# A change to a kernel

A Trainium2 kernel in raw Bass. Each change is traced through the code before it is run; then its result is given, and at the end why.

## The inputs

From the reference program:

~~~python
D_MODEL = 1024
BATCH = 1
SEQ = 256
DEPTH = 2
DEC_BATCH = 8
DEC_SEQ = 8
PAST_LEN = 2048
PAGE_SIZE = 128
N_META = 16
MIX_WIDTH = D_MODEL
POOL_WIDTH = MIX_WIDTH // 2
CONV_WIDTH = MIX_WIDTH - POOL_WIDTH
POOL_WINDOWS = (2, 4, 8, 16)
N_POOL_GROUPS = len(POOL_WINDOWS)
POOL_GROUP = POOL_WIDTH // N_POOL_GROUPS
POOL_BUF = max(POOL_WINDOWS) - 1
CONV_KERNEL = 31
CONV_BUF = CONV_KERNEL - 1
IN_COLS = POOL_WIDTH + 2 * CONV_WIDTH
D_FF = ((8 * D_MODEL // 3 + 255) // 256) * 256
N_EXPERTS = 8
TOP_K = 2
EXPERT_FF = 7 * D_MODEL // 2
N_DENSE = (DEPTH + 1) // 2
N_MOE = DEPTH // 2
RMS_EPS = 1e-6
LN_EPS = 1e-5
kernel_name = 'hybrid_pool_conformer_conv_decoder_step'
_drawn_inputs = setup_inputs
def setup_inputs(seed: int = 0) -> dict:
    key = jax.random.key(seed)
    ks = jax.random.split(key, 24)
    f32 = jnp.float32
    def nrm(k, shape, scale):
        return jax.random.normal(k, shape, f32) * scale
    return {
        'x_prompt': nrm(ks[0], (BATCH, SEQ, D_MODEL), 1.0),
        'x_sample': nrm(ks[1], (DEC_BATCH, DEC_SEQ, D_MODEL), 1.0),
        'state_pool': nrm(ks[2], (DEPTH, DEC_BATCH, POOL_BUF, POOL_WIDTH), 1.0),
        'state_conv': nrm(ks[3], (DEPTH, DEC_BATCH, CONV_BUF, CONV_WIDTH), 0.5),
        'meta_tokens': nrm(ks[4], (N_META, D_MODEL), 1.0),
        'norm1_g': 1.0 + nrm(ks[5], (DEPTH, D_MODEL), 0.02),
        'w_in': nrm(ks[6], (DEPTH, D_MODEL, IN_COLS), D_MODEL ** -0.5),
        'pool_w': nrm(ks[7], (DEPTH, N_POOL_GROUPS, POOL_GROUP, POOL_GROUP), POOL_GROUP ** -0.5),
        'pool_scale': 1.0 + nrm(ks[8], (DEPTH, POOL_WIDTH), 0.02),
        'conv_dw_w': nrm(ks[9], (DEPTH, CONV_KERNEL, CONV_WIDTH), CONV_KERNEL ** -0.5),
        'conv_dw_b': nrm(ks[10], (DEPTH, CONV_WIDTH), 0.02),
        'conv_ln_g': 1.0 + nrm(ks[11], (DEPTH, CONV_WIDTH), 0.02),
        'conv_ln_b': nrm(ks[12], (DEPTH, CONV_WIDTH), 0.02),
        'conv_pw_w': nrm(ks[13], (DEPTH, CONV_WIDTH, CONV_WIDTH), CONV_WIDTH ** -0.5),
        'w_out': nrm(ks[14], (DEPTH, MIX_WIDTH, D_MODEL), MIX_WIDTH ** -0.5),
        'norm2_g': 1.0 + nrm(ks[15], (DEPTH, D_MODEL), 0.02),
        'ffn_w_gate': nrm(ks[16], (N_DENSE, D_MODEL, D_FF), D_MODEL ** -0.5),
        'ffn_w_up': nrm(ks[17], (N_DENSE, D_MODEL, D_FF), D_MODEL ** -0.5),
        'ffn_w_down': nrm(ks[18], (N_DENSE, D_FF, D_MODEL), D_FF ** -0.5),
        'router_w': nrm(ks[19], (N_MOE, D_MODEL, N_EXPERTS), D_MODEL ** -0.5),
        'moe_w_gate': nrm(ks[20], (N_MOE, N_EXPERTS, D_MODEL, EXPERT_FF), D_MODEL ** -0.5),
        'moe_w_up': nrm(ks[21], (N_MOE, N_EXPERTS, D_MODEL, EXPERT_FF), D_MODEL ** -0.5),
        'moe_w_down': nrm(ks[22], (N_MOE, N_EXPERTS, EXPERT_FF, D_MODEL), EXPERT_FF ** -0.5),
        'final_norm_g': 1.0 + nrm(ks[23], (D_MODEL,), 0.02),
    }
def setup_inputs(seed=0):
    import zlib
    import numpy as np
    out = dict(_drawn_inputs(seed))
    spreads = {}
    factors = {}
    for name, (base, spread) in spreads.items():
        noise = np.random.default_rng([zlib.crc32(name.encode()), seed]).standard_normal(out[name].shape)
        drawn = base * np.exp(spread * noise) if base else spread * noise
        out[name] = jnp.asarray(drawn.astype(out[name].dtype))
    for name, factor in factors.items():
        out[name] = (out[name] * factor).astype(out[name].dtype)
    return out
~~~

## The kernel

This version passes the check below. Parts that the changes do not touch are left out, as marked.

~~~python
from contextlib import ExitStack
import concourse.bass as bass
from concourse import mybir
F32 = mybir.dt.float32
F32R = mybir.dt.float32r
I32 = mybir.dt.int32
U32 = mybir.dt.uint32
ALU = mybir.AluOpType
ACT = mybir.ActivationFunctionType
AX = mybir.AxisListType
ds = bass.ds
P = 128
MM_BANKS = 6
RAW = 6
SPLIT = 3
SLOT = 2048
RSQRT_SEED = float(0x5F3759DF)
def hybrid_trunk(nc, x_prompt, x_sample, state_pool, state_conv, meta_tokens, norm1_g, w_in, pool_w,
# ... lines 19 to 21 left out
    D = x_prompt.shape[2]
    SEQ, META = x_prompt.shape[1], meta_tokens.shape[0]
    DB, DS = x_sample.shape[0], x_sample.shape[1]
    L = w_in.shape[0]
# ... lines 26 to 28 left out
    TAPS = conv_dw_w.shape[1]
# ... lines 30 to 32 left out
    KD = D // P
    TP = META + SEQ
    T = TP + DB * DS
    TT = T // 3
    KC = CW // P
    NG = PW // P
    NFT = FF // P
    WINDOWS = [2 << g for g in range(NG)]
    assert (L, KD, KC, NG, T % 3) == (2, 8, 4, 4, 0) and TT <= P
    PSEG, CSEG = PB + TP, CB + TP
    PS1, CS1 = PB + DS, CB + DS
    PEXT, CEXT = PSEG + DB * PS1, CSEG + DB * CS1
    HB = DB // 2
    WIN_ORDER = [2, 4, 3, 5, 1, 0]
    POOL_ORDER = (2, 3, 0, 1)
# ... lines 48 to 54 stand in the diff
    W_AT, D_AT = (0, 1, 2, 5, 6, 11), (3, 4, 7, 8, 9, 10)
    S_POOL_W, S_PW, S_OUT = 12, 13, 14
    ACT_DIAG = (0, 1, 4, 5)
    MIX_SLOTS = 12 + N_DIAG
    DOWN_PARTS = [[6, 6, 5, 5], [6, 6, 5, 5], [8, 8, 6], [8, 8, 6]]
    FFN_BASE = MIX_SLOTS
# ... lines 61 to 63 left out
    MOE_BASE = MIX_BASE[1] + MIX_SLOTS
# ... lines 65 to 74 left out
    def turn_slot(j):
        return gate_slot(1) if j == 0 else down_slot(j - 1)
    HALF_DONE = (5, KD - 1)
    STATE_AFTER = 3
    GROUP = {}
# ... lines 80 to 86 stand in the diff
        plan(*[("win", l, 2 * WIN_ORDER[2] + i) for i in (0, 1)], ("conv", l, PE_TILES[0]))
        plan(*[("win", l, 2 * s + i) for s in WIN_ORDER[3:5] for i in (0, 1)])
        plan(*[("conv", l, c) for c in PE_TILES[1:]])
        plan(*[("win", l, g) for g in POOL_ORDER[2:]], *[("pool", l, g) for g in POOL_ORDER[:2]])
        plan(*[("pw", l, m) for m in range(KC)], *[("pool", l, g) for g in POOL_ORDER[2:]])
        for m in range(KD):
            plan(("wout", l, m))
            if l == 1 and m == STATE_AFTER:
                plan(*[("state", l, i) for i in range(5)])
            if l == 1 and m in HALF_DONE:
                plan(*[("htok", t, HALF_DONE.index(m)) for t in range(3)])
        if l == 0:
            plan(*[("state", l, i) for i in range(5)])
            plan(*[("gu", u, i) for u in range(FF // 256) for i in range(4)])
            plan(*[("down", m) for m in range(KD)])
    N_GROUPS = len(GROUP)
    xg = nc.dram_tensor("xg", (CHUNKS * P, D), F32, kind="Internal").ap()
    obuf = nc.dram_tensor("obuf", ((CHUNKS + 1) * P, D), F32, kind="Internal").ap()
    last_row = nc.dram_tensor("last_row", (T,), F32, kind="Internal").ap()
    xg_chunks = xg.rearrange("(c p) d -> c p d", p=P)
    obuf_chunks = obuf.rearrange("(c p) d -> c p d", p=P)
    with ExitStack() as ctx:
        def sem(name):
            return ctx.enter_context(nc.semaphore(name))
        def sb(name, shape, dt=F32, at=ctx):
            return at.enter_context(nc.sbuf_tensor(name, shape, dt))
        raw = sb("raw", [P, RAW, SLOT])
        w_hi = sb("w_hi", [P, SPLIT, SLOT], F32R)
        w_lo = sb("w_lo", [P, SPLIT, SLOT], F32R)
        h = sb("h", [P, KD, T])
        ident = sb("ident", [P, P])
        ones = sb("ones", [P, P])
        before = sb("before", [P, P])
# ... lines 120 to 123 left out
        params = sb("params", [P, 64 + L * KC * TAPS])
# ... lines 125 to 127 left out
        NG1, NG2, PSC, DWB, LNG, LNB = (0, KD), (16, KD), (32, NG), (40, KC), (48, KC), (56, KC)
# ... lines 129 to 137 left out
        x_hi = sb("x_hi", [P, KD, T], F32R, dense)
        x_lo = sb("x_lo", [P, KD, T], F32R, dense)
# ... lines 140 to 162 left out
        x_tok = sb("x_tok", [TT, 3, D], F32, first)
        par_rows = sb("par_rows", [64, P], F32, first)
# ... lines 165 to 194 left out
        row = sb("row", [TT, 3, 2], F32, moe)
# ... lines 196 to 206 left out
        sel_t = sb("sel_t", [P, T], F32R, moe)
# ... lines 208 to 221 left out
        ps = ctx.enter_context(nc.psum_tensor("ps", [P, 8, 512], F32))
        SUM_BANK, TOKEN_SUMS = ps[:, 6, 0:T], ps[0:TT, 7, 0:3]
        TAP_BANK, N_TAPS = ps[:, 6, 0:L * KC * TAPS], L * KC * TAPS
        G_, U_, T_, X0, X1 = (ps[:, i, :] for i in (0, 1, 2, 5, 6))
        D_ = ps[:, 3:5, :]
        LAST_BANKS = [ps[:, i, :] for i in (0, 1, 2, 5, 6, 7)]
        landed = [sem(f"landed{i}") for i in range(RAW)]
# ... lines 229 to 235 stand in the diff
        z_scaled, tanh_done, v_done = sem("z_scaled"), sem("tanh_done"), sem("v_done")
        pooled, pooled_hi, pooled_lo = sem("pooled"), sem("pooled_hi"), sem("pooled_lo")
        m_hi_done = sem("m_hi_done")
        e_hi_done, e_lo_done, y_ready = sem("e_hi_done"), sem("e_lo_done"), sem("y_ready")
        tap_hi_done, tap_lo_done = sem("tap_hi_done"), sem("tap_lo_done")
        diag_hi_act, diag_hi_dve = sem("diag_hi_act"), sem("diag_hi_dve")
        diag_lo_done, factors_done = sem("diag_lo_done"), sem("factors_done")
        ln_centred, ln_sq = sem("ln_centred"), sem("ln_sq")
        ln_scaled, ln_act, ln_lo = sem("ln_scaled"), sem("ln_act"), sem("ln_lo")
# ... lines 245 to 250 stand in the diff
        f_ready, f_hi_done, f_lo_done = sem("f_ready"), sem("f_hi_done"), sem("f_lo_done")
        state_stored = sem("state_stored")
        gb_landed, hn_sq = sem("gb_landed"), sem("hn_sq")
        rwg_done, logits_done, hot_done, ranks_done = sem("rwg_done"), sem("logits_done"), sem("hot_done"), sem("ranks_done")
# ... lines 255 to 270 left out
        def h_group(i, k):
            return GROUP[[("x", k), ("wout", 0, k), ("down", k)][i]] + 1
# ... lines 273 to 281 left out
        PIECES = token_pieces()
        SRC = {"meta": meta_tokens, "prompt": x_prompt[0], "sample": x_sample.rearrange("a b d -> (a b) d")}
# ... lines 284 to 326 left out
        def pooled_at(g):
            k, hi, lo = (4 + g, x_hi, x_lo) if g in POOL_ORDER[2:] else (g - 2, m_hi, m_lo)
# ... lines 329 to 379 left out
        def split_hi_dense(act, n):
            r, hi, lo = parts(n, slot_size(n))
            if is_diag(n):
                act.wait_ge(hi_done, n)
                act.sem_inc(hi_done, 1)
# ... lines 385 to 398 left out
            act.wait_ge(landed[n % RAW], loads(n))
            if n >= SPLIT:
                wait_used_dense(act, n - SPLIT)
            nc.scalar.activation(hi, r, ACT.Copy).then_inc(hi_done, 1)
        def split_lo_dense(dve, n):
            r, hi, lo = parts(n, slot_size(n))
            if is_diag(n):
                dve.wait_ge(lo_done, n)
                dve.sem_inc(lo_done, 1)
                l, k = DIAG[n]
                if k not in ACT_DIAG:
# ... lines 410 to 412 left out
                    nc.vector.tensor_tensor(
                        hi.rearrange("p (k n) -> p k n", k=taps), ident[:].unsqueeze(1).broadcast_to([P, taps, P]),
# ... lines 415 to 417 left out
            dve.wait_ge(hi_done, n + 1)
            nc.vector.tensor_tensor(lo, r, hi.bitcast(F32), ALU.subtract).then_inc(lo_done, 1)
        def split_hi_pass(act, p, i):
            n = MOE_BASE + i
            r, hi, _ = parts(n)
            act.wait_ge(landed[n % RAW], p * (16 * ES // RAW) + loads(n))
            wait_used_pass(act, p, i - SPLIT)
            nc.scalar.activation(hi, r, ACT.Copy).then_inc(hi_done, 1)
        def split_lo_pass(dve, p, i):
            r, hi, lo = parts(MOE_BASE + i)
            dve.wait_ge(hi_done, p * ES + (MOE_BASE + i + 1))
            nc.vector.tensor_tensor(lo, r, hi.bitcast(F32), ALU.subtract).then_inc(lo_done, 1)
        block = ctx.enter_context(nc.Block())
        @block.sync
# ... lines 432 to 445 stand in the diff
                    for dst in ([xg_chunks[c]] if c < CHUNKS else []) + [obuf_chunks[c]]:
                        sp.dma_start(dst.rearrange("p (k n) -> p k n", k=KD),
                                     ones[:].unsqueeze(1).broadcast_to([P, KD, P])).then_inc(filled, 16)
            def load_expert(p, e):
                for j in range(NJ):
# ... lines 451 to 454 left out
                    for i, w, half, jj in todo:
# ... lines 456 to 458 left out
                        if w is moe_w_down:
                            src = we[:, (4 * jj + 2 * half) * P:(4 * jj + 2 * half + 2) * P, :]
                            src = src.rearrange("a (k p) n -> p (a k) n", p=P)
                            dst = raw_slot(n).rearrange("p (k n) -> p k n", k=2)
                        else:
                            src = we[:, 4 * half * P:4 * (half + 1) * P, 512 * jj:512 * (jj + 1)]
                            src = src.rearrange("a (k p) n -> p (a k) n", p=P)
                            dst = raw_slot(n).rearrange("p (k n) -> p k n", k=4)
                        sp.dma_start(dst, src).then_inc(landed[n % RAW], 16)
                        if i == gate_slot(2):
                            sp.wait_ge(x_rows, 1)
                            sp.wait_ge(gather_done, p * 2 + 2)
                            sp.dma_start(xs[:], xg_chunks[ds(p + 1, 1)].rearrange("a p d -> p (a d)")
                                         ).then_inc(x_in, 16)
                        if i == gate_slot(3):
                            sp.wait_ge(o_done, p * 2 + 2)
                            sp.dma_start(obuf_chunks[ds(p, 1)].rearrange("a p d -> p (a d)"), o[:]
                                         ).then_inc(o_stored, 16)
            sp.wait_ge(filled, 16 * (2 * CHUNKS + 1))
            with sp.Fori(0, NE) as p:
                load_expert(p, p)
            sp.wait_ge(extra_done, 1)
# ... lines 481 to 487 left out
            sp.wait_ge(o_stored, n_pass * 16 + 16)
            sp.sem_inc(o_early, 1)
            n_out = 0
            for t, r, m, name, row in PIECES:
                if name != "meta":
                    sp.wait_ge(fin_out, t + 1)
                    sp.dma_start(DST[name][row:row + m, :], yt[r:r + m, t, :]).then_inc(stored, 16)
                    n_out += 1
            sp.wait_ge(stored, 16 * n_out)
            sp.wait_ge(state_stored, 16 * 5 * L)
        @block.gpsimd
        def _(pool):
# ... lines 500 to 518 left out
            def squares(i):
                if i > 1:
                    pool.wait_ge(sums_done, SUMS[("norm", i - 1)] + 1)
                for k in range(KD):
                    pool.wait_ge(evac, h_group(i, k))
# ... lines 524 to 529 left out
            def mixer_layer(l):
                if l == 0:
                    pool.wait_ge(landed[0], 16)
                pool.dma_start(state_io[:, 0, :], state_pool[l].rearrange("b r d -> (b r) d")
                               ).then_inc(past_landed, 16)
                for i in (0, 1):
                    pool.dma_start(state_io[:, 1 + i, :],
                                   state_conv[l, HB * i:HB * (i + 1)].rearrange("b r d -> (b r) d")
                                   ).then_inc(past_landed, 16)
                if l:
                    squares(2 * l)
                else:
                    pool.wait_ge(evac, GROUP[("x", KD - 1)] + 1)
                    pool.wait_ge(taps_read, 1)
# ... lines 544 to 546 left out
                for g in POOL_ORDER:
                    pool.wait_ge(evac, GROUP[("win", l, g)] + 1)
                    src, shift = pool_ext[:, g, :], 1
                    for s in range(g + 1):
                        dst = win_sum[:, s % 2, :]
                        lo = 2 * shift - 1
                        link(nc.gpsimd.tensor_tensor(dst[:, lo:PEXT], src[:, lo:PEXT],
                                                     src[:, lo - shift:PEXT - shift], ALU.add))
                        src, shift = dst, 2 * shift
                    mean, win = win_sum[:, (g + 1) % 2, :], WINDOWS[g]
# ... lines 557 to 575 left out
                else:
                    pool.wait_ge(mm_done, GROUP[("pool", 1, POOL_ORDER[-1])] + 1)
# ... lines 578 to 580 left out
                for i, (dst, rows) in enumerate(state_dsts(l)):
                    pool.wait_ge(evac, GROUP[("state", l, i)] + 1)
                    pool.dma_start(dst, state_io[0:rows, i, :]).then_inc(state_stored, 16)
# ... lines 584 to 643 left out
            pool.dma_start(last_bc, last_row.rearrange("(a t) -> a t", a=1).broadcast_to([P, T])).then_inc(last_landed, 16)
# ... lines 645 to 660 left out
        def gu_bank(uu, x):
            return ps[:, (GU0 + 4 * uu + x) % MM_BANKS, 0:T]
        def split_hi_gu(act, i, s):
            r, hi, _ = parts(FFN_BASE + s)
            act.wait_ge(landed[(FFN_BASE + s) % RAW], i * 16 + loads(FFN_BASE + s))
            act.wait_ge(mm_done, i * 12 + (GU0 + 2 * (s - SPLIT + 1)))
            nc.scalar.activation(hi, r, ACT.Copy).then_inc(hi_done, 1)
        def split_lo_gu(dve, i, s):
            r, hi, lo = parts(FFN_BASE + s)
            dve.wait_ge(hi_done, i * 6 + (FFN_BASE + s + 1))
            nc.vector.tensor_tensor(lo, r, hi.bitcast(F32), ALU.subtract).then_inc(lo_done, 1)
        @block.scalar
        def _(act):
            split_to, split_at = splitter(act, split_hi_dense)
            step = [0]
            for (at, n), w in ((NG1, norm1_g), (NG2, norm2_g), (PSC, pool_scale), (DWB, conv_dw_b),
                               (LNG, conv_ln_g), (LNB, conv_ln_b)):
                act.dma_start(par_rows[at:at + L * n, :], w.rearrange("l (k p) -> (l k) p", p=P)
                              ).then_inc(par_landed, 16)
            act.dma_start(dw_rows[:], conv_dw_w.rearrange("l t c -> t l c")).then_inc(taps_landed, 16)
            def x_hi_parts(i, l, which, ks=range(KD)):
                for k in ks:
                    if k == 0:
                        act.wait_ge(evac, max(h_group(i, 0), GROUP[("params",)] + 1))
                    act.wait_ge(evac, h_group(i, k))
                    nc.scalar.activation(x_hi[:, k, :], h[:, k, :], ACT.Copy, scale=col(l, which, k)
                                         ).then_inc(x_hi_done, 1)
# ... lines 688 to 694 stand in the diff
                        nc.scalar.activation(flat, x_tok[:, t, :], ACT.Square, accum_out=nt[0:TT, t, 3:4]
                                             ).then_inc(x_sq_done, 1)
                    act.dma_start(rw[:], router_w[0].rearrange("(k p) e -> p k e", p=P)).then_inc(rw_landed, 16)
                    act.wait_ge(taps_read, 1)
                    nc.scalar.activation(tap_hi[:], params[:, 64:], ACT.Copy).then_inc(tap_hi_done, 1)
                split_to(b + W_AT[2])
                split_to(b + D_AT[0])
                def gated(half):
                    for i in (0, 1):
                        c = 2 * half + i
# ... lines 705 to 708 left out
                    for q, c in enumerate(PE_TILES):
                        if c // 2 == half:
                            act.wait_ge(v_done, 8 * l + 2 * c + 1)
                            nc.scalar.activation(e_hi[:, q, :], conv_ext[:, c, 0:CSEG], ACT.Copy
                                                 ).then_inc(e_hi_done, 1)
                gated(0)
                split_to(b + D_AT[2])
                gated(1)
                def pooled_high(g):
                    q = POOL_ORDER.index(g)
                    act.wait_ge(pooled, NG * l + q + 1)
                    nc.scalar.activation(pooled_at(g)[0], y_pool[:, g, :], ACT.Copy).then_inc(pooled_hi, 1)
                def m_high(name, k, scale):
                    act.wait_ge(mm_done, GROUP[name] + 1)
# ... lines 723 to 726 left out
                split_to(b + D_AT[5])
                pooled_high(POOL_ORDER[1])
                split_to(b + S_PW)
# ... lines 730 to 732 left out
                for c in range(KC):
# ... lines 734 to 738 left out
                    if c == 0:
                        act.wait_ge(mm_done, GROUP[("win", l, 2 * WIN_ORDER[-1] + 1)] + 1)
                    nc.scalar.activation(x_hi[:, c, :], z[:, c, :], ACT.Copy).then_inc(ln_act, 1)
                for g in POOL_ORDER[:2]:
                    m_high(("pool", l, g), g, col(l, PSC, g))
                split_to(b + S_OUT)
# ... lines 745 to 748 left out
                    m_high(("pw", l, m), NG + m, 1.0)
                for g in POOL_ORDER[2:]:
                    m_high(("pool", l, g), g, col(l, PSC, g))
                for s in range(4):
# ... lines 753 to 759 stand in the diff
                split(2 * uu + 2)
                for x in (0, 1):
                    act.wait_ge(gate_scaled, u * 2 + (x + 1))
                    nc.scalar.activation(gs[:, x, :], gs[:, x, :], ACT.Silu).then_inc(silu_done, 1)
                split(2 * uu + 3)
                for x in (0, 1):
                    act.wait_ge(f_ready, u * 2 + (x + 1))
                    nc.scalar.activation(f_hi[:, ds(u * 2 + x, 1), :], us[:, x:x + 1, :], ACT.Copy
# ... lines 768 to 771 left out
            split_at[0] = FFN_BASE + 6 * LOOPS + 2
            for uu in range(FU - 3 * LOOPS):
                gate_up(LOOPS, uu, lambda s: split_to(FFN_BASE + 6 * LOOPS + s))
            n = DOWN_BASE
            for c, ks in enumerate(DOWN_PARTS):
                for _ in ks:
                    split_to(n + 2)
                    n += 1
                x_hi_parts(2, 1, NG1, (2 * c, 2 * c + 1))
# ... lines 781 to 787 left out
            token_squares(og[:, 0], [(t, 0) for t in range(3)], lambda t, i: act.wait_ge(evac, GROUP[("htok", t, 0)] + 1), hn_sq)
            act.wait_ge(evac, GROUP[("htok", 0, 1)])
            for t in range(3):
                act.wait_ge(mm_done, GROUP[("htok", t, 1)] + 1)
                nc.scalar.activation(yt[:, t, 512:1024], ps[0:TT, GROUP[("htok", t, 1)] % MM_BANKS, :], ACT.Copy
                                     ).then_inc(evac, 1)
            token_squares(og[:, 0], [(t, 1) for t in range(3)], lambda t, i: act.wait_ge(evac, GROUP[("htok", t, 1)] + 1), hn_sq)
            act.wait_ge(gap_done, 1)
            for t in range(3):
                act.wait_ge(hn_done, 3 + t + 1)
                nc.scalar.activation(hs[:, t, :], hn[:, t, :], ACT.Copy, scale=nt[0:TT, t, 1:2]).then_inc(hn_scaled, 1)
# ... lines 799 to 804 left out
            def out_copy(p):
                act.wait_ge(d_done, p + 1)
                act.wait_ge(o_stored, p * 16 + 16)
                for i in (0, 1):
                    nc.scalar.activation(o[:, 512 * i:512 * (i + 1)], D_[:, i, :], ACT.Copy).then_inc(o_done, 1)
# ... lines 810 to 840 left out
            for i in (0, 1):
                nc.scalar.activation(o_hi[:, 512 * i:512 * (i + 1)], D_[:, i, :], ACT.Copy).then_inc(o_hi_done, 1)
# ... lines 843 to 845 left out
        def _(dve):
            split_to, split_at = splitter(dve, split_lo_dense)
# ... lines 848 to 852 left out
            def bank(name):
                return ps[:, GROUP[name] % MM_BANKS, :]
            def made(name):
                dve.wait_ge(mm_done, GROUP[name] + 1)
# ... lines 857 to 868 left out
            def rstd_by_token(name, n, eps):
# ... lines 870 to 877 left out
                nc.vector.tensor_tensor(spread_in.rearrange("p (t n) -> p t n", t=3),
                                        ident[0:TT, 0:TT].unsqueeze(1).broadcast_to([TT, 3, TT]),
                                        nt[0:TT, :, 1:2].broadcast_to([TT, 3, TT]), ALU.mult
                                        ).then_inc(factors_done, 1)
            def x_lo_parts(i, l, which, ks=range(KD)):
                for k in ks:
                    dve.wait_ge(x_hi_done, KD * i + k + 1)
# ... lines 885 to 897 stand in the diff
                    nc.vector.tensor_copy(state_io[0:rows, i, :], bank(("state", l, i))[0:rows, :]).then_inc(evac, 1)
            def mixer_layer(l):
                b = MIX_BASE[l]
                def conv_prompt(c, taps):
                    src, dst = conv_ext[:, c], y[:, c, 0:TP]
                    for j in taps:
                        if j == (PE_TAPS[-1] if c == PE_TILES[-1] else 0):
                            link(nc.vector.tensor_scalar(dst, src[:, j:j + TP], tap(l, c, j), col(l, DWB, c),
                                                         ALU.mult, ALU.add))
                        else:
                            link(nc.vector.scalar_tensor_tensor(dst, src[:, j:j + TP], tap(l, c, j), dst,
                                                                ALU.mult, ALU.add))
                def conv_samples(c):
                    at = 64 + (l * KC + c) * TAPS
                    taps = params[:, at:at + TAPS].unsqueeze(1).unsqueeze(1).broadcast_to([P, HB, DS, TAPS])
                    prod_s = z[:].rearrange("p k t -> p (k t)")[:, 0:HB * DS * TAPS].rearrange(
                        "p (b t j) -> p b t j", b=HB, t=DS)
                    for i in (0, 1):
                        past = samples(conv_ext[:, c, CSEG:CEXT])[:, HB * i:HB * (i + 1), :]
                        windows = bass.AP(past.tensor, past.offset, [*past.ap[0:2], [1, DS], [1, TAPS]])
                        link(nc.vector.tensor_tensor(prod_s, windows, taps, ALU.mult))
# ... lines 919 to 926 stand in the diff
                    link(nc.vector.tensor_copy(params[:, 64:], TAP_BANK))
                    dve.sem_inc(taps_read, 1)
                    rstd_by_token(("norm", 0), D, 1e-6)
                split_to(b + 2)
                if l == 0:
                    dve.wait_ge(tap_hi_done, 1)
                    nc.vector.tensor_tensor(tap_lo[:], params[:, 64:], tap_hi[:].bitcast(F32), ALU.subtract
# ... lines 934 to 936 left out
                split_to(b + 3)
# ... lines 938 to 940 left out
                def value(half):
                    for i in (0, 1):
                        g = ("win", l, 2 * WIN_ORDER[2 * half] + i)
                        made(g)
                        nc.vector.scalar_tensor_tensor(z[:, i, :], bank(g)[:, 0:T], 0.5, rstd[:], ALU.mult, ALU.mult
                                                       ).then_inc(evac, 1)
                def gate(half):
                    for i in (0, 1):
                        g = ("win", l, 2 * WIN_ORDER[2 * half + 1] + i)
                        made(g)
                        link(nc.vector.tensor_tensor(z[:, 2 + i, :], bank(g)[:, 0:T], rstd[:], ALU.mult))
                        dve.sem_inc(z_scaled, 1)
                        dve.sem_inc(evac, 1)
                def gated(half):
# ... lines 955 to 962 left out
                    dve.wait_ge(v_done, 8 * l + 4 * (half + 1))
                    for q, c in enumerate(PE_TILES):
                        if c // 2 == half:
                            dve.wait_ge(e_hi_done, len(PE_TILES) * l + q + 1)
                            nc.vector.tensor_tensor(e_lo[:, q, :], conv_ext[:, c, 0:CSEG], e_hi[:, q, :].bitcast(F32),
                                                    ALU.subtract).then_inc(e_lo_done, 1)
# ... lines 969 to 974 left out
                ).then_inc(evac, 1)
                for i in (0, 1):
# ... lines 977 to 980 left out
                    ).then_inc(evac, 1)
                dve.wait_ge(ext_zero, l + 1)
                gated(0)
                dve.wait_ge(evac, GROUP[("past_conv", l, 1)] + 1)
# ... lines 985 to 990 left out
                def pool_in(s, i):
                    g = 2 * WIN_ORDER[s] + i
                    made(("win", l, g))
                    link(nc.vector.tensor_tensor(pool_ext[:, g, PB:PSEG], bank(("win", l, g))[:, 0:TP],
                                                 rstd[:, 0:TP], ALU.mult))
                    nc.vector.tensor_tensor(samples(pool_ext[:, g, PSEG:PEXT])[:, :, PB:PS1],
                                            samples(bank(("win", l, g))[:, TP:T]), samples(rstd[:, TP:T]),
                                            ALU.mult).then_inc(evac, 1)
                def conv_from_pe(c):
# ... lines 1000 to 1005 left out
                    dve.sem_inc(evac, 1)
# ... lines 1007 to 1020 left out
                def pooled_low(g):
                    hi, lo = pooled_at(g)
                    dve.wait_ge(pooled_hi, NG * l + POOL_ORDER.index(g) + 1)
                    nc.vector.tensor_tensor(lo, y_pool[:, g, :], hi.bitcast(F32), ALU.subtract).then_inc(pooled_lo, 1)
                def m_low(name, k, scale=None):
                    dve.wait_ge(m_hi_done, KD * l + M_ORDER.index(k) + 1)
                    src, hi = bank(name)[:, 0:T], m_hi[:, k, :].bitcast(F32)
                    ins = (nc.vector.tensor_tensor(m_lo[:, k, :], src, hi, ALU.subtract) if scale is None else
                           nc.vector.scalar_tensor_tensor(m_lo[:, k, :], src, scale, hi, ALU.mult, ALU.subtract))
                    ins.then_inc(evac, 1)
# ... lines 1031 to 1073 left out
                for s in range(4):
                    for i in (0, 1):
                        m = 2 * s + i
                        made(("wout", l, m))
                        nc.vector.tensor_tensor(h[:, m, :], h[:, m, :], bank(("wout", l, m))[:, 0:T], ALU.add
                                                ).then_inc(evac, 1)
                    if l == 1 and m == STATE_AFTER:
                        copy_states(1)
                    if l == 1 and m == HALF_DONE[0]:
                        for t in range(3):
                            made(("htok", t, 0))
                            nc.vector.tensor_copy(yt[:, t, 0:512], bank(("htok", t, 0))[0:TT, :]).then_inc(evac, 1)
                        dve.wait_ge(gb_landed, 32)
                        for t in range(3):
                            dve.wait_ge(evac, GROUP[("htok", t, 0)] + 1)
# ... lines 1089 to 1103 left out
            def gate_up(i, uu, split):
                u = i * 3 + uu
                split(2 * uu + 2)
                for x in (0, 1):
                    dve.wait_ge(mm_done, u * 4 + (GU0 + x + 1))
                    nc.vector.tensor_tensor(gs[:, x, :], gu_bank(uu, x), rstd[:], ALU.mult).then_inc(gate_scaled, 1)
                dve.wait_ge(gate_scaled, u * 2 + 2)
                dve.sem_inc(evac, 2)
                split(2 * uu + 3)
                for x in (0, 1):
                    dve.wait_ge(mm_done, u * 4 + (GU0 + x + 3))
                    nc.vector.tensor_tensor(us[:, x, :], gu_bank(uu, 2 + x), rstd[:], ALU.mult).then_inc(evac, 1)
                dve.wait_ge(evac, u * 4 + (GU0 + 4))
# ... lines 1117 to 1131 left out
            for c, ks in enumerate(DOWN_PARTS):
# ... lines 1133 to 1137 left out
                for i in (0, 1):
# ... lines 1139 to 1141 left out
                    nc.vector.tensor_tensor(hh, hh, bank(name)[:, 0:T], ALU.add).then_inc(evac, 1)
# ... lines 1143 to 1166 left out
            for t in range(3):
                dve.wait_ge(evac, GROUP[("htok", t, 1)] + 1)
# ... lines 1169 to 1185 left out
            dve.wait_ge(evac, N_GROUPS)
# ... lines 1187 to 1206 left out
            nc.vector.tensor_copy(row_i[:], row[:]).then_inc(rows_done, 1)
# ... lines 1208 to 1221 left out
            def gathered_lo(p):
                for i, x in enumerate((X0, X1)):
                    dve.wait_ge(xg_hi_done, p * 2 + (i + 1))
                    nc.vector.tensor_tensor(xg_lo[:, 4 * i:4 * i + 4, :], x.rearrange("p (k s) -> p k s", k=4),
                                            xg_hi[:, 4 * i:4 * i + 4, :].bitcast(F32), ALU.subtract).then_inc(xg_lo_done, 1)
# ... lines 1227 to 1231 left out
            def expert_pass(p):
                def after(i):
                    for j in range(NJ):
# ... lines 1235 to 1237 left out
                        if i == turn_slot(j):
                            dve.wait_ge(ft_hi_done, c + 1)
                            nc.vector.tensor_tensor(ft_lo[:, j % 2], T_.rearrange("p (k s) -> p k s", k=4),
                                                    ft_hi[:, j % 2].bitcast(F32), ALU.subtract).then_inc(ft_lo_done, 1)
# ... lines 1242 to 1261 left out
            for i in (0, 1):
                dve.wait_ge(o_hi_done, i + 1)
                cols = slice(512 * i, 512 * (i + 1))
# ... lines 1265 to 1271 left out
            for i in (0, 1):
                for t in range(3):
                    dve.wait_ge(last_done, 3 * i + t + 1)
                    cols = yt[:, t, 512 * i:512 * (i + 1)]
# ... lines 1276 to 1283 left out
        def _(pe):
            def bank(name):
                return ps[:, GROUP[name] % MM_BANKS, :]
            def group(name):
                q = GROUP[name]
                if q >= MM_BANKS:
                    pe.wait_ge(evac, q - MM_BANKS + 1)
                return ps[:, q % MM_BANKS, :]
            def mm3(out, a_hi, a_lo, b_hi, b_lo, start, stop):
                nc.tensor.matmul(out, a_hi, b_hi, start=start, stop=False)
                nc.tensor.matmul(out, a_hi, b_lo, start=False, stop=False)
                return nc.tensor.matmul(out, a_lo, b_hi, start=False, stop=stop)
            def dense_slot(n, ncol):
                size = slot_size(n)
                _, hi, lo = parts(n, size)
                return (x.rearrange("p (k n) -> p k n", n=ncol) for x in (hi, lo))
            def sums(name, rhs, ready, count):
# ... lines 1301 to 1303 left out
                for c, x in enumerate(rhs):
# ... lines 1305 to 1316 left out
                pe.wait_ge(sums_read, SUMS[name])
                pe.wait_ge(factors_done, n)
                nc.tensor.matmul(SUM_BANK, ones[0:TT, :], spread_in, start=True, stop=True).then_inc(sums_done, 1)
            def keep_busy(n):
                for _ in range(n):
# ... lines 1322 to 1338 stand in the diff
                nk = slot_size(n) // ncol
                for k in range(nk):
                    if k_ready:
                        k_ready(k)
                    cols = slice(P * i, P * (i + 1))
                    ins = mm3(out[:, 0:T], hi[:, k, cols], lo[:, k, cols], x_hi[:, k, :], x_lo[:, k, :],
                              k == 0, k == nk - 1)
                ins.then_inc(mm_done, 1)
            def split_ready(n):
                pe.wait_ge(lo_done, n + 1)
            def turn_states(l):
# ... lines 1350 to 1355 left out
                for i, (_, rows) in enumerate(state_dsts(l)):
                    out = group(("state", l, i))
                    for g in range(NG):
                        ins = nc.tensor.transpose(out[0:rows, P * g:P * (g + 1)], srcs[i](g), ident[:])
                    ins.then_inc(mm_done, 1)
            def mixer_layer(l):
                b = MIX_BASE[l]
                def w_in_slot(s, halves=(0, 1)):
                    n = b + W_AT[s]
                    split_ready(n)
                    for i in halves:
# ... lines 1367 to 1385 stand in the diff
                out = group(("past_pool", l))
                for g in range(NG):
                    ins = nc.tensor.transpose(out[:, n_rows * g:n_rows * (g + 1)], state_io[:, 0, P * g:P * (g + 1)],
                                              ident[0:n_rows, 0:n_rows])
                ins.then_inc(mm_done, 1)
                for i in (0, 1):
                    out = group(("past_conv", l, i))
                    for c in (0, 1):
                        for hb in (0, 1):
                            at = n_rows * (2 * c + hb)
                            ins = nc.tensor.transpose(out[:, at:at + n_rows],
                                                      state_io[:, 1 + hb, P * (2 * i + c):P * (2 * i + c + 1)],
                                                      ident[0:n_rows, 0:n_rows])
                    ins.then_inc(mm_done, 1)
                w_in_slot(2)
# ... lines 1401 to 1406 left out
                for q, c in enumerate(PE_TILES):
                    if q == 1:
                        w_in_slot(3)
                        w_in_slot(4)
                    out = group(("conv", l, c))
                    pe.wait_ge(e_lo_done, len(PE_TILES) * l + q + 1)
                    for k, (first, end) in enumerate(DIAG_PARTS[q]):
# ... lines 1414 to 1422 left out
                        hi, lo = dense_slot(n, P)
# ... lines 1424 to 1426 left out
                        ins.then_inc(mm_done if k else w_used, 1)
                def pool_map(g):
                    out = group(("pool", l, g))
                    hi, lo = dense_slot(b + S_POOL_W, P)
                    pe.wait_ge(pooled_lo, NG * l + POOL_ORDER.index(g) + 1)
                    x = pooled_at(g)
                    mm3(out[:, 0:T], hi[:, g, :], lo[:, g, :], x[0], x[1], True, True).then_inc(mm_done, 1)
# ... lines 1434 to 1450 left out
                def logits(k):
                    pe.wait_ge(evac, GROUP[("wout", 1, k)] + 1)
# ... lines 1453 to 1459 left out
                for s in range(4):
                    split_ready(b + S_OUT + s)
                    hi, lo = dense_slot(b + S_OUT + s, 256)
                    for i in (0, 1):
                        out = group(("wout", l, 2 * s + i))
                        for k in M_ORDER:
                            if s == 0 and i == 0:
                                pe.wait_ge(evac, GROUP[("pool", l, k) if k < NG else ("pw", l, k - NG)] + 1)
                            cols = slice(P * i, P * (i + 1))
                            ins = mm3(out[:, 0:T], hi[:, k, cols], lo[:, k, cols], m_hi[:, k, :], m_lo[:, k, :],
                                      k == M_ORDER[0], k == M_ORDER[-1])
                        ins.then_inc(mm_done, 1)
# ... lines 1472 to 1480 left out
                    if l == 1 and m in HALF_DONE:
                        i = HALF_DONE.index(m)
                        for t in range(3):
# ... lines 1484 to 1487 left out
                            ins.then_inc(mm_done, 1)
# ... lines 1489 to 1492 left out
            pe.wait_ge(x_lo_done, KD * 2)
            def gate_up(i, uu):
                u = i * 3 + uu
                for s in (0, 1):
                    pe.wait_ge(lo_done, u * 2 + (FFN_BASE + s + 1))
                    hi, lo = dense_slot(FFN_BASE + 2 * uu + s, 256)
                    for x in (0, 1):
                        pe.wait_ge(evac, u * 4 + (GU0 + 2 * s + x - MM_BANKS + 1))
                        for k in range(KD):
                            cols = slice(P * x, P * (x + 1))
                            ins = mm3(gu_bank(uu, 2 * s + x), hi[:, k, cols], lo[:, k, cols], x_hi[:, k, :], x_lo[:, k, :],
                                      k == 0, k == KD - 1)
                        ins.then_inc(mm_done, 1)
# ... lines 1506 to 1511 left out
            for c, ks in enumerate(DOWN_PARTS):
                outs = [group(("down", 2 * c + i)) for i in (0, 1)]
                k0 = 0
                for part, nk in enumerate(ks):
                    split_ready(n)
                    hi, lo = dense_slot(n, 256)
                    pe.wait_ge(f_lo_done, min(k0 + nk, NFT))
                    for i in (0, 1):
                        for k in range(nk):
                            cols = slice(P * i, P * (i + 1))
                            ins = mm3(outs[i][:, 0:T], hi[:, k, cols], lo[:, k, cols], f_hi[:, k0 + k, :], f_lo[:, k0 + k, :],
                                      k0 + k == 0, k0 + k == NFT - 1)
                        if part == len(ks) - 1:
                            ins.then_inc(mm_done, 1)
# ... lines 1526 to 1551 left out
            def expert_pass(p):
# ... lines 1553 to 1558 left out
                def hidden(j, slot0, out, done):
                    for half in (0, 1):
                        i = slot0 + half
                        pe.wait_ge(lo_done, p * ES + (MOE_BASE + i + 1))
                        _, hi, lo = (x.rearrange("p (k n) -> p k n", k=4) for x in parts(MOE_BASE + i))
# ... lines 1564 to 1566 left out
                        ins.then_inc(done if half else w_used, 1)
                        if i == turn_slot(0):
                            turn(0)
                def down(j):
# ... lines 1571 to 1573 left out
                    for half in (0, 1):
                        i = down_slot(j) + half
                        pe.wait_ge(lo_done, p * ES + (MOE_BASE + i + 1))
                        _, hi, lo = (x.rearrange("p (k n) -> p k n", k=2) for x in parts(MOE_BASE + i))
                        for k in range(2):
                            for d in (0, 1):
                                cols = slice(512 * d, 512 * (d + 1))
# ... lines 1581 to 1583 left out
                        ins.then_inc(d_done if j == NJ - 1 and half else w_used, 1)
# ... lines 1585 to 1609 left out
            for i in (0, 1):
                pe.wait_ge(o_lo_done, i + 1)
                for t in range(3):
                    out = LAST_BANKS[3 * i + t][0:TT, :]
                    cols = slice(512 * i, 512 * (i + 1))
# ... lines 1615 to 1620 left out
def kernel(**inputs):
# ... lines 1622 to 1633 left out
    outs = [inputs["x_prompt"].shape, inputs["x_sample"].shape,
# ... lines 1635 to 1641 left out
~~~

## The check

Each version is built for the chip and then run in the instruction-level simulator with its race detector on. The run must end, and the outputs must be finite and agree with the reference within bounds. A version can fail by a data race, a semaphore race, a deadlock, NaN or inf, wrong values, a read of memory that it has not written, or a refusal by the build. The simulator fills memory that was never written with NaN and refuses most reads of bytes that still belong to an earlier tile. The race detector takes semaphore waits and drains, with what follows from them, as order. Queue order serves between TensorE's matmuls and transposes, except in the row-tile case below; on another engine it does not order a compute instruction's write after an earlier compute instruction's read, whatever the distance. It also counts as data races, when nothing orders them, two engines on one PSUM bank and 32-partition quadrant, reads included; two matmuls from different row tiles of one tiling mode into one bank and quadrant; and two Pool instructions in which different Q7 cores both read or both write the same 16 partitions, the cores being counted from each operand's start partition. A wait on an engine's compute instruction covers its earlier compute instructions. Most reads of SBUF or PSUM bytes last written under another tensor's name are refused, padding included.

## Change 1, to the kernel above

~~~diff
--- before.py
+++ after.py
@@ -48,7 +48,7 @@
     PE_TILES, DVE_TILE = (0, 2, 3), 1
     Y_ORDER = (1, 0, 2, 3)
     DIAG_TAPS = SLOT // P
-    WARM = (12, 8, 14)
+    WARM = (12, 10)
     PE_TAPS = (TAPS, TAPS, TAPS - 1)
     DIAG_PARTS = [[(0, DIAG_TAPS), (DIAG_TAPS, n)] for n in PE_TAPS]
     N_DIAG = 2 * len(PE_TILES)
@@ -80,7 +80,7 @@
     def plan(*names):
         for name in names:
             GROUP[name] = len(GROUP)
-    plan(("params",), *[("x", k) for k in range(KD)])
+    plan(*[("x", k) for k in range(KD // 2)], ("params",), *[("x", k) for k in range(KD // 2, KD)])
     for l in range(L):
         plan(*[("win", l, 2 * s + i) for s in WIN_ORDER[:2] for i in (0, 1)])
         plan(("past_pool", l), ("past_conv", l, 0), ("past_conv", l, 1))
@@ -229,7 +229,8 @@
         hi_done, lo_done, w_used = sem("hi_done"), sem("lo_done"), sem("w_used")
         mm_done, evac = sem("mm_done"), sem("evac")
         consts = sem("consts")
-        x_landed, par_landed, past_landed = sem("x_landed"), sem("par_landed"), sem("past_landed")
+        x_first, x_landed, par_landed, past_landed = (
+            sem(n) for n in ("x_first", "x_landed", "par_landed", "past_landed"))
         x_hi_done, x_lo_done = sem("x_hi_done"), sem("x_lo_done")
         sq_ready, sums_done, sums_read = sem("sq_ready"), sem("sums_done"), sem("sums_read")
         ext_zero = sem("ext_zero")
@@ -245,6 +246,7 @@
         sq_pair, sq_sum = sem("sq_pair"), sem("sq_sum")
         taps_landed, taps_turned, taps_read, x_sq_done = (
             sem(n) for n in ("taps_landed", "taps_turned", "taps_read", "x_sq_done"))
+        half_landed, half_hi_done, half_lo_done = sem("half_landed"), sem("half_hi_done"), sem("half_lo_done")
         packed = sem("packed")
         rw_landed = sem("rw_landed")
         gate_scaled, silu_done = sem("gate_scaled"), sem("silu_done")
@@ -432,14 +434,21 @@
         def _(sp):
             def reuse(n):
                 sp.wait_ge(lo_done, n - RAW + 1)
-            for t, r, m, name, row in PIECES:
-                sp.dma_start(x_tok[r:r + m, t, :], SRC[name][row:row + m, :]).then_inc(x_landed, 16)
+            for i, (t, r, m, name, row) in enumerate(PIECES):
+                sp.dma_start(x_tok[r:r + m, t, :], SRC[name][row:row + m, :]
+                             ).then_inc(x_landed if i >= len(PIECES) - 2 else x_first, 16)
             for n, (src, nk, ncol) in enumerate(SLOTS):
                 if is_diag(n):
                     continue
                 if n >= RAW:
                     reuse(n)
                 dst = raw[:, n % RAW, 0:nk * ncol].rearrange("p (k n) -> p k n", k=nk)
+                if n == 0:
+                    sp.wait_ge(x_first, 16 * (len(PIECES) - 2))
+                    sp.dma_start(dst[:, 0:nk // 2], src[:, 0:nk // 2]).then_inc(half_landed, 16)
+                    sp.dma_start(dst[:, nk // 2:nk], src[:, nk // 2:nk]).then_inc(landed[0], 16)
+                    sp.wait_ge(half_landed, 16)
+                    continue
                 sp.dma_start(dst, src).then_inc(landed[n % RAW], 16)
                 if FFN_BASE + RAW <= n <= FFN_BASE + RAW + CHUNKS:
                     c = n - FFN_BASE - RAW
@@ -688,7 +697,6 @@
             def mixer_layer(l):
                 b = MIX_BASE[l]
                 if l == 0:
-                    x_hi_parts(0, 0, NG1)
                     split_to(b + W_AT[1])
                     for t, dump in enumerate((y, z, scratch)):
                         flat = dump[0:TT].rearrange("p k t -> p (k t)")[:, 0:D]
@@ -753,7 +761,18 @@
                     split_to(b + S_OUT + 2 + s)
                     if l == 0:
                         x_hi_parts(1, 0, NG2, (2 * s, 2 * s + 1))
-            split_to(0)
+            half = SLOT // 2
+            act.wait_ge(half_landed, 16)
+            nc.scalar.activation(w_hi[:, 0, 0:half], raw[:, 0, 0:half], ACT.Copy).then_inc(half_hi_done, 1)
+            for k in range(KD // 2, KD):
+                act.wait_ge(evac, GROUP[("x", k)])
+                act.wait_ge(mm_done, GROUP[("x", k)] + 1)
+                nc.scalar.activation(h[:, k, :], ps[:, GROUP[("x", k)] % MM_BANKS, 0:T], ACT.Copy).then_inc(evac, 1)
+            x_hi_parts(0, 0, NG1, range(KD // 2))
+            act.wait_ge(landed[0], 16)
+            nc.scalar.activation(w_hi[:, 0, half:SLOT], raw[:, 0, half:SLOT], ACT.Copy).then_inc(hi_done, 1)
+            split_at[0] = 1
+            x_hi_parts(0, 0, NG1, range(KD // 2, KD))
             mixer_layer(0)
             def gate_up(i, uu, split):
                 u = i * 3 + uu
@@ -885,13 +904,23 @@
                     nc.vector.scalar_tensor_tensor(x_lo[:, k, :], h[:, k, :], col(l, which, k),
                                                    x_hi[:, k, :].bitcast(F32), ALU.mult, ALU.subtract
                                                    ).then_inc(x_lo_done, 1)
+            for k in range(KD // 2):
+                made(("x", k))
+                nc.vector.tensor_copy(h[:, k, :], bank(("x", k))[:, 0:T]).then_inc(evac, 1)
             made(("params",))
             nc.vector.tensor_copy(params[:, 0:64], bank(("params",))[:, 0:64]).then_inc(evac, 1)
-            for k in range(KD):
-                made(("x", k))
-                nc.vector.tensor_copy(h[:, k, :], bank(("x", k))[:, 0:T]).then_inc(evac, 1)
-            split_to(0)
+            half = SLOT // 2
+            dve.wait_ge(half_hi_done, 1)
+            nc.vector.tensor_tensor(w_lo[:, 0, 0:half], raw[:, 0, 0:half], w_hi[:, 0, 0:half].bitcast(F32), ALU.subtract
+                                    ).then_inc(half_lo_done, 1)
+            dve.wait_ge(evac, GROUP[("params",)] + 1)
+            x_lo_parts(0, 0, NG1, range(KD // 2))
+            dve.wait_ge(hi_done, 1)
+            nc.vector.tensor_tensor(w_lo[:, 0, half:SLOT], raw[:, 0, half:SLOT], w_hi[:, 0, half:SLOT].bitcast(F32),
+                                    ALU.subtract).then_inc(lo_done, 1)
+            split_at[0] = 1
             dve.wait_ge(evac, GROUP[("x", KD - 1)] + 1)
+            x_lo_parts(0, 0, NG1, range(KD // 2, KD))
             def copy_states(l):
                 for i, (_, rows) in enumerate(state_dsts(l)):
                     made(("state", l, i))
@@ -919,8 +948,6 @@
                         out = y[:, c, TP + HB * DS * i:TP + HB * DS * (i + 1)]
                         link(nc.vector.tensor_reduce(out.rearrange("p (b t) -> p b t", b=HB), prod_s, AX.X, ALU.add))
                     link(nc.vector.tensor_scalar(y[:, c, TP:T], y[:, c, TP:T], col(l, DWB, c), None, ALU.add))
-                if l == 0:
-                    x_lo_parts(0, 0, NG1)
                 split_to(b + 1)
                 if l == 0:
                     dve.wait_ge(taps_turned, 1)
@@ -1322,17 +1349,18 @@
                     nc.tensor.matmul(ps[:, 7, 0:P], ident[:], ones[:], start=True, stop=True)
             pe.wait_ge(consts, 1)
             keep_busy(WARM[0])
-            pe.wait_ge(par_landed, 16 * 6)
-            out = group(("params",))
-            nc.tensor.transpose(out[:, 0:64], par_rows[:], ident[0:64, 0:64]).then_inc(mm_done, 1)
-            keep_busy(WARM[1])
-            pe.wait_ge(x_landed, 16 * len(PIECES))
+            pe.wait_ge(x_first, 16 * (len(PIECES) - 2))
+            pe.wait_ge(x_landed, 32)
             for k in range(KD):
+                if k == KD // 2:
+                    pe.wait_ge(par_landed, 16 * 6)
+                    out = group(("params",))
+                    nc.tensor.transpose(out[:, 0:64], par_rows[:], ident[0:64, 0:64]).then_inc(mm_done, 1)
                 out = group(("x", k))
                 for t in range(3):
                     ins = nc.tensor.transpose(out[:, TT * t:TT * (t + 1)], x_tok[:, t, P * k:P * (k + 1)], ident[0:TT, 0:TT])
                 ins.then_inc(mm_done, 1)
-            keep_busy(WARM[2])
+            keep_busy(WARM[1])
             def project(name_of, n, i, ncol, k_ready):
                 out = group(name_of)
                 hi, lo = dense_slot(n, ncol)
@@ -1367,19 +1395,33 @@
                         ready = (lambda k: pe.wait_ge(x_lo_done, KD * 2 * l + k + 1)) if s == 0 and i == 0 else None
                         project(("win", l, 2 * WIN_ORDER[s] + i), n, i, 256, ready)
                 if l == 0:
-                    w_in_slot(0, (0,))
+                    outs = [group(("win", 0, 2 * WIN_ORDER[0] + i)) for i in (0, 1)]
+                    hi, lo = dense_slot(0, 256)
+                    for q in (0, 1):
+                        if q:
+                            split_ready(0)
+                        else:
+                            pe.wait_ge(half_lo_done, 1)
+                        for i in (0, 1):
+                            cols = slice(P * i, P * (i + 1))
+                            for k in range(q * KD // 2, (q + 1) * KD // 2):
+                                pe.wait_ge(x_lo_done, k + 1)
+                                ins = mm3(outs[i][:, 0:T], hi[:, k, cols], lo[:, k, cols], x_hi[:, k, :], x_lo[:, k, :],
+                                          k == 0, k == KD - 1)
+                            if q:
+                                ins.then_inc(mm_done, 1)
                     pe.wait_ge(taps_landed, 16)
                     for o in range(L * KC):
                         ins = nc.tensor.transpose(TAP_BANK[:, TAPS * o:TAPS * (o + 1)],
                                                   dw_rows[:, o // KC, P * (o % KC):P * (o % KC + 1)],
                                                   ident[0:TAPS, 0:TAPS])
                     ins.then_inc(taps_turned, 1)
-                    w_in_slot(0, (1,))
-                    pe.wait_ge(taps_read, 1)
                 else:
                     w_in_slot(0)
                     token_sums(("norm", 2 * l), sqs, sq_ready, 2 * l)
                 w_in_slot(1)
+                if l == 0:
+                    pe.wait_ge(taps_read, 1)
                 spread(("spread norm", 2 * l), 2 * l + 1)
                 pe.wait_ge(past_landed, 16 * 3 * (l + 1))
                 n_rows = DB * PB
~~~

### Trace

1. The hunks, in order.
   - `WARM = (12, 10)` replaces three warm counts.
   - `plan` puts `params` between x3 and x4.
   - New semaphores are `x_first`, `half_landed`, `half_hi_done` and `half_lo_done`.
   - SP splits the piece increments over two semaphores and loads slot 0 as two DMAs.
   - ACT loses one `x_hi_parts` in the mixer. It gains the slot 0 half splits and the copies of x4 to x7 into `h`.
   - DVE copies x0 to x3 and params, makes the `w_lo` halves and runs `x_lo_parts` in two ranges. The mixer's call goes.
   - PE transposes params after x3, interleaves two win groups by halves of k, and moves `pe.wait_ge(taps_read, 1)` behind `w_in_slot(1)`.

2. Group numbers. x0..x3 = 0..3, params = 4, x4..x7 = 5..8. The total is still 9, so every later number stays. Banks are x0–x3 in 0–3, params in 4, x4 in 5, x5 in 0, x6 in 1, x7 in 2. PE issues x0..x3, params, x4..x7, so `mm_done` rises in the same order. `WARM[0]` and `WARM[1]` are the uses in the changed text; no printed line indexes 2.

3. Pieces. With TT = 112: t0 holds meta 16 and prompt 96, t1 prompt 112, t2 prompt 48 and sample 64. That is five pieces: three on `x_first` (48) and two on `x_landed` (32). PE waits `16 * (len(PIECES) - 2)` = 48 and then 32. Each wait takes the full sum of its semaphore, so no subset of increments can meet it. Could an old wait for 80 on `x_landed` survive? The printed one is replaced; the left-out lines cannot be checked.
   ACT's Square reads of `x_tok` come after its `mm_done` waits for x4 to x7, which follow PE's two waits.

4. Slot 0 DMA. For 8 × 256 columns, `dst[:, 0:4]` covers raw columns 0..1023 and `dst[:, 4:8]` covers 1024..2047, matching `half` = 1024. The first increments `half_landed`, the second `landed[0]`, 16 each, one DMA per semaphore. The Trainium skill's DMA page says that two DMAs on a queue are not ordered and that only the full 16 means landed. ACT waits each separately before reading its half, so that is respected. Slot 6 reuses raw slot 0 after `lo_done` ≥ 1. That increment sits on DVE's second subtract, which follows its first subtract and a wait on ACT's second copy. Hence all four reads are covered.

5. `evac` now has two writers at the start. Can a wait be met by the wrong one? DVE raises 1..4 for x0..x3 and 5 for params. ACT for x4 waits `evac` ≥ GROUP = 5 and `mm_done` ≥ 6, then raises to 6. For x5 it waits 6, x6 7, x7 8, ending at 9. DVE raises nothing more until after `dve.wait_ge(evac, GROUP[("x", KD - 1)] + 1)` = 9. The increments form a single chain, so each value has one meaning.

6. PSUM reuse. x5 (q = 6, bank 0) waits `evac` ≥ 1, x6 ≥ 2, x7 ≥ 3: DVE's reads of x0, x1, x2. The win pair is q = 9 and 10, banks 3 and 4, waiting 4 and 5: x3 and params. `w_in_slot(1)` is q = 11 and 12, banks 5 and 0, waiting 6 and 7: ACT's reads of x4 and x5. Past groups q = 13, 14 wait 8 and 9 for banks 1 and 2. ACT reads bank 5 while PE writes 0, 1, 2; DVE is past its bank reads by then. No two engines meet in a bank.

7. `h` and params. `x_hi_parts(0..3)` waits at k = 0 for max(1, 5) = 5, so params and h0..h3 are complete. For k = 4..7 it waits 6..9, ACT's own completed copies, which orders its same-engine read after write. DVE waits `GROUP[("params",)] + 1` = 5 before its own read of params and h; the skill's VectorE page says that the DRAIN does not make such a read safe. For k ≥ 4 it has waited 9. `x_hi_done` keeps k order, and each `x_lo` waits k + 1.

8. Weight halves. DVE waits `half_hi_done` ≥ 1 before the first subtract and `hi_done` ≥ 1 before the second. Is `split_at[0] = 1` the right next slot? At the layer's end `split_to(b + S_OUT + 2 + s)` reaches 14 + 5 = 19 = FFN_BASE + 1, while the later `split_at[0] = FFN_BASE + 6 * LOOPS + 2` names the next slot. So `split_to` is inclusive, `split_at` is the next index, and 1 is right after slot 0. Both counters stand at 1, as n + 1 waits expect.

9. PE interleave. q = 0 waits `half_lo_done` and `x_lo_done` 1..4, runs k 0..3 into bank 3 and then bank 4; q = 1 waits `lo_done` ≥ 1 and `x_lo_done` 5..8, runs k 4..7. Two open groups would damage each other's bits only in one bank; these are separate banks, so each `start` at k = 0 clears only its own. `mm_done` is raised once per bank, 10 then 11, in group order. `hi[:, k, cols]` for k < 4 stays in columns below 1024. The HI operands follow through DVE's waits on ACT.

10. Taps. The transposes write bank 6 and raise `taps_turned`. The removed early `taps_read` wait frees only `w_in_slot(1)`, which writes banks 5 and 0. `spread` is the next printed writer of bank 6 and still follows `taps_read`, raised after DVE's linked copy. DVE reaches that copy after `split_to(1)`, which needs nothing from PE here.

11. Cycle search. SP needs the x pieces; ACT's first wait needs only SP. DVE's x0..x3 need PE, params needs the ACT-issued DMAs, queued before these waits. ACT x4 needs evac 5. DVE's first subtract needs only ACT's first copy, and `x_lo` 0..3 only `x_hi` 0..3. DVE's wait for `hi_done` needs ACT after `landed[0]`. No edge points back. Slot 3's release is `wait_used_dense`, whose body is left out; the pair's `mm_done` values it could use are unchanged.

12. Operands: ACT copies PSUM to SBUF, DVE subtracts SBUF tensors of the same start partition; both legal. `half` in the outer scopes is shadowed by the inner functions' parameters.

13. Weighing: no fault appears. The riskiest new access is ACT's share of the `evac` chain and `h` writes; `act.wait_ge(evac, GROUP[("x", k)])` closes it. What remains is unseen lines that might still count `x_landed` or overlay `par_rows`. The forecast is a pass.

Verdict before the run: it passes the check (chance of passing: 88 in 100).

### Result

The version passed the check.

## Why change 1 passed

A near version failed with a semaphore race:

~~~text
SemaphoreRace: SP (I-58) waits for semaphore $112 x_landed >= 48, which can be met by SP (I-52) (incremented it to 16), SP (I-53) (incremented it to 32), SP (I-54) (incremented it to 48) and also by SP (I-54) (incremented it to 48), SP (I-55) (incremented it to 64), SP (I-56) (incremented it to 80): on hardware the wait may pass after either.
~~~

From that version to this one:

~~~diff
--- before.py
+++ after.py
@@ -230,5 +230,6 @@
         mm_done, evac = sem("mm_done"), sem("evac")
         consts = sem("consts")
-        x_landed, par_landed, past_landed = sem("x_landed"), sem("par_landed"), sem("past_landed")
+        x_first, x_landed, par_landed, past_landed = (
+            sem(n) for n in ("x_first", "x_landed", "par_landed", "past_landed"))
         x_hi_done, x_lo_done = sem("x_hi_done"), sem("x_lo_done")
         sq_ready, sums_done, sums_read = sem("sq_ready"), sem("sums_done"), sem("sums_read")
@@ -434,6 +435,7 @@
             def reuse(n):
                 sp.wait_ge(lo_done, n - RAW + 1)
-            for t, r, m, name, row in PIECES:
-                sp.dma_start(x_tok[r:r + m, t, :], SRC[name][row:row + m, :]).then_inc(x_landed, 16)
+            for i, (t, r, m, name, row) in enumerate(PIECES):
+                sp.dma_start(x_tok[r:r + m, t, :], SRC[name][row:row + m, :]
+                             ).then_inc(x_landed if i >= len(PIECES) - 2 else x_first, 16)
             for n, (src, nk, ncol) in enumerate(SLOTS):
                 if is_diag(n):
@@ -443,5 +445,5 @@
                 dst = raw[:, n % RAW, 0:nk * ncol].rearrange("p (k n) -> p k n", k=nk)
                 if n == 0:
-                    sp.wait_ge(x_landed, 16 * (len(PIECES) - 2))
+                    sp.wait_ge(x_first, 16 * (len(PIECES) - 2))
                     sp.dma_start(dst[:, 0:nk // 2], src[:, 0:nk // 2]).then_inc(half_landed, 16)
                     sp.dma_start(dst[:, nk // 2:nk], src[:, nk // 2:nk]).then_inc(landed[0], 16)
@@ -1348,5 +1350,6 @@
             pe.wait_ge(consts, 1)
             keep_busy(WARM[0])
-            pe.wait_ge(x_landed, 16 * len(PIECES))
+            pe.wait_ge(x_first, 16 * (len(PIECES) - 2))
+            pe.wait_ge(x_landed, 32)
             for k in range(KD):
                 if k == KD // 2:
~~~

The easiest place to break was SP's new wait ahead of the slot 0 load. It wants three of the five `x_tok` loads, and all five go out back to back on one queue. The Trainium skill's DMA page says that completion is not FIFO per issuing engine and that an intermediate count does not tell which bytes have landed. The passing line is `.then_inc(x_landed if i >= len(PIECES) - 2 else x_first, 16)`. `x_first` ends at 48 and `x_landed` at 32, and SP and PE wait for those full totals, so only one set of increments meets each wait.

In the near version all five raised `x_landed` to 80, and SP waited for 48. The message says that I-52, I-53 and I-54 can meet it, and also I-54, I-55 and I-56. That ambiguity is the rule which decides the case; it comes from the message, and the skill page agrees.

PE's wait in the near version was the full 80, so the message does not blame it. SP's wait only delays weight DMAs into `raw`; in the printed lines no read of `x_tok` rests on it. The harm on a chip was therefore likely timing only (not run).

The other risk, two engines raising `evac`, is closed by `act.wait_ge(evac, GROUP[("x", k)])`, which makes one chain from 1 to 9.

The trace in hindsight. The forecast was right. Step 3 decided it: five pieces, 48 on `x_first` and 32 on `x_landed`, each wait taking its semaphore's full sum. Step 13 nevertheless named the `evac` chain as the riskiest access, while the near run failed at the piece semaphores; step 5 does close that chain, 1 to 5 by DVE and 6 to 9 by ACT.

Step 3's doubt about an old `x_landed` wait, step 11's about `wait_used_dense` and step 13's about an overlay of `par_rows` rested on left-out lines. The pass settles these for the simulator. Step 8 inferred that `split_to` is inclusive from printed calls, since its body is left out; the pass agrees.

To carry over. When a change makes an engine wait for only some of several DMAs in flight, check that those DMAs have a semaphore of their own and that the wait takes its full total, unless every increment that the wait does not count is ordered after the wait or after the increments that it counts.
